# A change to a kernel

A Trainium2 kernel in raw Bass. Each change is traced through the code before it is run; then its result is given, and at the end why.

## The inputs

From the reference program:

~~~python
D_MODEL = 1024
BATCH = 1
SEQ = 256
DEPTH = 2
HEAD_DIM = 64
A_WIDTH = D_MODEL // 2
A_HEADS = A_WIDTH // HEAD_DIM
DILATED_BRANCHES = ((128, 1), (512, 4), (2048, 16))
BLOCK = 128
B_WIDTH = D_MODEL // 2
B_GROUPS = 4
B_GROUP_CH = B_WIDTH // B_GROUPS
CHUNK = 128
C_WIDTH = D_MODEL // 2
CONV_WIDTH = 31
D_WIDTH = D_MODEL // 2
D_HEADS = D_WIDTH // HEAD_DIM
N_BUCKETS = 32
MAX_DISTANCE = 2048
N_GROUPS = 4
EXPERTS_PER_GROUP = 4
N_EXPERTS = N_GROUPS * EXPERTS_PER_GROUP
EXPERT_TOP_K = 2
D_EXPERT = D_MODEL // 2
EPS = 1e-6
NEG = -1e30
N_EVEN = (DEPTH + 1) // 2
N_ODD = DEPTH // 2
DEPTH_2 = 1
GRID_W = 64
D_A = D_MODEL
A_BLOCKS = 16
A_BW = D_A // A_BLOCKS
CONV_W = 4
RG_C = 8.0
N_HEADS = 16
D_B = N_HEADS * HEAD_DIM
WIN_R = 8
WIN_C = 16
IN_SPLITS = (D_A, D_A, D_B, D_B, D_B, D_B, D_MODEL, D_MODEL)
IN_COLS = sum(IN_SPLITS)
_drawn_inputs = setup_inputs
def setup_inputs(seed=0):
    out = dict(first_inputs(seed))
    for name, value in second_inputs(seed + 1).items():
        if name != "x":
            out[name + "_2"] = value
    return out
def setup_inputs(seed=0):
    import zlib
    import numpy as np
    out = dict(_drawn_inputs(seed))
    spreads = {}
    factors = {'ev_gmlp_ln_g': 3.842,
     'ev_gmlp_ln_b': 8.0,
     'ev_b_s': 2.827,
     'od_b_dw': 7.937,
     'od_conv_ln_g': 2.678,
     'od_conv_ln_b': 8.0,
     'moe_b_group': 8.0,
     'moe_b_router': 8.0,
     'g_pre_2': 3.391,
     'b_r_f_2': 50.764,
     'b_i_f_2': 29.635,
     'b_r_b_2': 59.419,
     'b_i_b_2': 29.833,
     'rpb_2': 8.0,
     'g_final_2': 8.53,
     'conv_b_2': 4.234}
    for name, (base, spread) in spreads.items():
        noise = np.random.default_rng([zlib.crc32(name.encode()), seed]).standard_normal(out[name].shape)
        drawn = base * np.exp(spread * noise) if base else spread * noise
        out[name] = __import__('jax').numpy.asarray(drawn.astype(out[name].dtype))
    for name, factor in factors.items():
        out[name] = (out[name] * factor).astype(out[name].dtype)
    return out
~~~

## The kernel

This version passes the check below. Parts that the changes do not touch are left out, as marked.

~~~python
from contextlib import ExitStack
import numpy as np
import concourse.bass as bass
from concourse import mybir
F32 = mybir.dt.float32
BF16 = mybir.dt.bfloat16
I32 = mybir.dt.int32
ALU = mybir.AluOpType
ACT = mybir.ActivationFunctionType
AX = mybir.AxisListType.X
P = 128
D = 1024
# ... lines 13 to 35 left out
K_ID, K_GE, K_LT, K_ONE, K_NEG, K_NAM, K_IOTA, K_W = 0, 128, 256, 384, 512, 640, 704, 832
# ... lines 37 to 92 left out
def program(nc, a, out):
    ctx = ExitStack()
    with ctx:
        named = {}
        def sem(name):
            if name not in named:
                named[name] = ctx.enter_context(nc.semaphore(name))
            return named[name]
        def sb(name, shape, dt=F32):
# ... lines 102 to 125 left out
        ps = [ctx.enter_context(nc.psum_tensor(f"bank{n}", [P, 512], F32)) for n in range(8)]
# ... lines 127 to 194 left out
        ident = kc[:, K_ID:K_ID + P]
        ge = kc[:, K_GE:K_GE + P]
        lt = kc[:, K_LT:K_LT + P]
        ones = kc[:, K_ONE:K_ONE + P]
# ... lines 199 to 306 left out
        def _(sp):
# ... lines 308 to 351 left out
        def _(pe):
# ... lines 353 to 392 left out
                if t:
                    mm.then_inc(unit_done if b else bank_full[k0], 1)
            def quarter_by_token(name, lhs, q):
                b, part = divmod(q, 2)
                if q == 0:
                    held[name] = weights()
                k0 = bank_of(name, b)
                for k in range(4 * part, 4 * part + 4):
                    mm = pe.matmul(ps[k0][:, :], lhs[:, k, b * P:(b + 1) * P], held[name][:, k, :],
                                   start=(k == 0), stop=(k == KT - 1))
                if part:
                    mm.then_inc(unit_done if b else bank_full[k0], 1)
            def by_token(name, lhs, middle=lambda: None, order=range(KT), arrived=lambda b, k: None):
                w = weights()
                for b in range(TT):
                    if b:
                        middle()
                    k0 = bank_of(name, b)
                    for i, k in enumerate(order):
                        arrived(b, k)
                        mm = pe.matmul(ps[k0][:, :], lhs[:, k, b * P:(b + 1) * P], w[:, k, :],
                                       start=(i == 0), stop=(i == KT - 1))
                    mm.then_inc(unit_done if b else bank_full[k0], 1)
            def group_main(group, parts=range(4)):
                bank, side = group_bank(group), group // 6
                for r in parts:
                    if r == 0 and group in (0, 6):
                        pe.wait_ge(sem("setup_ready"), 4 if group else 1)
                    elif r == 0:
                        pe.wait_ge(sem("ada_ready"), 4 * group)
                    w = weights(2048)
                    for k in (2 * r, 2 * r + 1):
                        for g in range(4):
                            mm = pe.matmul(bank[32 * g:32 * g + 32, :], c_rep[:, side, k, :],
                                           w[:, k % 2, 512 * g:512 * g + 512], start=(k == 0), stop=(k == KT - 1),
                                           tile_position=(0, 32 * g))
                    mm.then_inc(unit_done, 1)
            def group_whole(group, last):
                pe.wait_ge(sem("ada_ready"), 4 * group)
                pe.wait_ge(sem("modulation_summed"), summed_at(unit_of[f"ada{last}"]))
                part = sum_of(last)
                for g in range(4):
                    mm = pe.matmul(group_bank(group)[32 * g:32 * g + 32, :], ones[:, 0:32],
# ... lines 436 to 441 stand in the diff
                for c in range(4):
                    mm = pe.matmul(ps[4][:, 4 * c:4 * c + 4], part[:, c * P:(c + 1) * P], one_of_32,
                                   start=True, stop=True)
                mm.then_inc(sem("ada_cols_full"), 1)
            def last_columns():
                pe.wait_ge(sem("ada_ready"), 28)
                for n in (28, 29):
                    pe.wait_ge(sem("modulation_summed"), summed_at(unit_of[f"ada{n}"]))
                    part = sum_of(n)
                    for c in range(4):
                        o = 4 * (n - 28) + c
                        mm = pe.matmul(ps[4][:, o:o + 1], part[:, c * P:(c + 1) * P], ones[:, 0:1],
                                       start=True, stop=True)
                mm.then_inc(sem("ada_cols_full"), 1)
            def gate_row(name, b):
                if b == 0:
                    pe.wait_ge(sem("diag_ready"), "BD".index(name[-1]) + 1)
                k0 = bank_of(name, b)
                pe.matmul(ps[k0][:, :], ones, gate_diag[:, b * 512:(b + 1) * 512], start=True, stop=True)\
                  .then_inc(bank_full[k0], 1)
            def turn_x():
                pe.wait_ge(sem("xn_ready_act"), 1)
                pe.wait_ge(sem("xn_ready_dve"), 1)
                for b in range(4):
                    for k in (2 * b, 2 * b + 1):
                        for t in range(TT):
                            o = (k % 2) * S + t * P
                            mm = pe.transpose(ps[b][:, o:o + P], xn[:, t, k * P:(k + 1) * P], ident)
                    mm.then_inc(sem("turned"), 1)
            def turn_half(r, t, part):
                for k in range(4 * part, 4 * part + 4):
                    mm = pe.transpose(turned_bank(r, t, part)[:, k % 4 * P:k % 4 * P + P],
                                      xn[:, t, k * P:(k + 1) * P], ident)
                return mm
            def turn_tile(r, t):
                no = r - 1
                pe.wait_ge(sem("xn_dve"), 2 * no + t + 1)
                if t == 1:
                    pe.wait_ge(sem("xn_act"), no + 1)
                for part in range(2):
                    turn_half(r, t, part).then_inc(sem("tile_turned"), 1)
            def state_there(r):
                def arrived(k):
                    if r == 0:
                        engine, n = ("dve" if k % 4 >= 2 else "act"), 2 * (k // 4) + (k % 2 if k else 1)
                    else:
                        engine, n = ("act", k) if k < 4 else ("dve", k - 4)
                    pe.wait_ge(sem(f"hT_{engine}"), 4 * r + n + 1)
                return arrived
            def turn_rows(which, blocks):
                rows_wait(pe, which)
                for n, rows in blocks:
                    mm = pe.transpose(ps[5][:, n * P:n * P + rows], stage[0:rows, n, :], ident[0:rows, 0:rows])
                mm.then_inc(sem("cv_full"), 1)
            pe.wait_ge(sem("kc_loaded"), 16)
            turn_rows("urgent", ((0, P),))
            group_main(0, (0,))
            pe.wait_ge(sem("onehot_loaded"), 32)
            pe.wait_ge(sem("constants_ready"), 1)
            pe.matmul(ps[7][0:8, 0:384], rel_ext[0:64, :], onehot[0:64, :], start=True, stop=True)\
              .then_inc(sem("setup_full"), 1)
# ... lines 503 to 508 stand in the diff
            mm.then_inc(sem("setup_full"), 1)
# ... lines 510 to 515 stand in the diff
                ks, qs = ([v[64 * half:64 * half + 64, p, :] for half in range(2)] for v in (kT, qT))
                for half in range(2):
                    pe.matmul(ps[6 + half][:, 0:S], qs[half][:, P:S], ks[half], start=True, stop=True)
                for half in range(2):
                    pe.matmul(ps[6 + half][:, S:S + P], qs[half][:, 0:P], ks[half][:, 0:P], start=True, stop=True)\
                      .then_inc(sem("scores_full"), 1)
            def stick_scores(p):
                pe.wait_ge(sem("o_taken"), 8 if p < 3 else 10)
                banks = [stick_bank(2 * p + half) for half in range(2)]
                ks, qs = ([v[64 * half:64 * half + 64, p, :] for half in range(2)] for v in (kT, qT))
                for half in range(2):
                    pe.matmul(banks[half][:, 0:S], ks[half][:, 0:P], qs[half], start=True, stop=True)
                for half in range(2):
                    pe.matmul(banks[half][:, S:S + P], ks[half][:, P:S], qs[half][:, P:S], start=False, stop=True,
                              skip_group_check=True).then_inc(sem("scores_full"), 1)
            def stick_sums(p):
                for h in (2 * p, 2 * p + 1):
                    pe.wait_ge(sem("probs_ready"), 8 + h + 1)
                    sp_h, bank = sp_sb[:, h % 4, :], stick_bank(h)
                    pe.matmul(bank[:, 0:S], neg_ge, sp_h[:, 0:S], start=False, stop=True, skip_group_check=True)
                    pe.matmul(bank[:, S:S + P], neg_ge, sp_h[:, S:S + P], start=False, stop=True,
                              skip_group_check=True)
                    pe.matmul(bank[:, P:S], neg_ones, sp_h[:, S:S + P], start=False, stop=True,
                              skip_group_check=True).then_inc(sem("probsT_full"), 1)
            def stick_values(p):
                pe.wait_ge(sem("probsT_ready"), 8 + 2 * p + 2)
                bank = stick_bank(2 * p)
                outs = [bank[64 * half:64 * half + 64, 0:S] for half in range(2)]
                vs = [v_tok[:, :, 64 * (2 * p + half):64 * (2 * p + half) + 64] for half in range(2)]
                for half in range(2):
                    pe.matmul(outs[half], vs[half][:, 0, :], att_sb[:, half, 0:S], start=True, stop=True)
                for half in range(2):
                    mm = pe.matmul(outs[half][:, P:S], vs[half][:, 1, :], att_sb[:, half, S:S + P], start=False, stop=True,
                                   skip_group_check=True)
                mm.then_inc(sem("o_full"), 2)
            def pair_scores(p):
                if p:
                    pe.wait_ge(sem("max_ready"), 8 + 2 * p)
                for t in range(TT):
                    for half in range(2):
                        q, k = (v[64 * half:64 * half + 64, p % 4, :] for v in (qT, kT))
                        mm = pe.matmul(ps[6 + half][:, t * S:(t + 1) * S], q[:, t * P:(t + 1) * P], k,
                                       start=True, stop=True)
                        if t:
                            mm.then_inc(sem("scores_full"), 1)
            def turn_near(h):
# ... lines 562 to 567 left out
                for m, blk in enumerate((p[:, 0:P], p[:, S:S + P], p[:, P:S], p[:, S + P:2 * S])):
                    mm = pe.transpose(ps[5][:, m * P:(m + 1) * P], blk, ident)
                mm.then_inc(sem("probsT_full"), 1)
            def pair_values(p):
# ... lines 572 to 575 left out
                        c = 64 * (2 * p % 8 + half)
                        mm = pe.matmul(ps[4][64 * half:64 * half + 64, 0:S], v_tok[:, t, c:c + 64],
                                       near_prT[half][:, t * S:(t + 1) * S], start=(t == 0), stop=(t == TT - 1),
                                       skip_group_check=True)
                mm.then_inc(sem("o_full"), 2)
            def turn(h):
                pe.wait_ge(sem("probs_ready"), h + 1)
                if h % 2:
                    pe.wait_ge(sem("probsT_ready"), h)
                elif h:
                    pe.wait_ge(sem("o_taken"), h)
                p = pr[:, h % 2, :]
                for m, blk in enumerate((p[:, S:S + P], p[:, 0:P], p[:, P:S])):
                    mm = pe.transpose(ps[5][:, m * P:(m + 1) * P], blk, ident)
                mm.then_inc(sem("probsT_full"), 1)
            def values(p):
                pe.wait_ge(sem("probsT_ready"), 2 * p + 2)
                outs = [ps[5][64 * half:64 * half + 64, 0:S] for half in range(2)]
                vs = [v_tok[:, :, 64 * (2 * p + half):64 * (2 * p + half) + 64] for half in range(2)]
                for half in range(2):
                    pe.matmul(outs[half], vs[half][:, 0, :], dilated_prT[half][:, 0:S], start=True, stop=True)
                for half in range(2):
                    mm = pe.matmul(outs[half][:, P:S], vs[half][:, 1, :], dilated_prT[half][:, S:S + P], start=False,
                                   stop=True, skip_group_check=True)
                mm.then_inc(sem("o_full"), 2)
            def experts(layer):
                first = moe_start[layer]
                gate = ("gateB", "gateD")[layer]
                pe.wait_ge(sem("rw_loaded"), 16 * 7 * (layer + 1))
                group = ROUTED_GROUPS[layer]
                pe.wait_ge(sem("ada_ready"), 4 * group)
                for r in range(2):
                    for g in range(4):
                        state_there(2 * layer + 1)(4 * r + g)
                        mm = pe.matmul(ps[4][32 * g:32 * g + 32, 0:S], rw[:, 4 * r + g, :], hT[:, 4 * r + g, :],
                                       start=(r == 0), stop=(r == 1), tile_position=(0, 32 * g))
                mm.then_inc(sem("routing_sums_full"), 1)
                gate_row(gate, 0)
                pe.wait_ge(sem("constants_ready"), 2 * layer + 2)
                pe.wait_ge(sem("routed"), 4 * layer + 1)
                for t in range(TT):
                    mm = pe.matmul(ps[4][:, S + 20 * t:S + 20 * t + 20], logit_parts[:, t * P:(t + 1) * P], sel,
                                   start=True, stop=True)
                mm.then_inc(sem("routing_sums_full"), 1)
# ... lines 620 to 625 stand in the diff
                pe.matmul(ps[4][:, 400:416], ones, mask[:, 0, :], start=True, stop=False)
                pe.matmul(ps[4][:, 400:416], lt, mask[:, 1, :], start=False, stop=True)
                pe.matmul(ps[4][:, 416:432], ones, mask[:, 0, :], start=True, stop=False)
                pe.matmul(ps[4][:, 416:432], ones, mask[:, 1, :], start=False, stop=True)\
                  .then_inc(sem("routing_sums_full"), 1)
                group_main(group, (3,))
                def left_over():
                    pe.wait_ge(sem("ada_part_taken"), copied_at(group))
                    pe.wait_ge(sem("routed"), 4 * layer + 4)
                    pe.matmul(ps[5][:, 480:512], ones, rt[:, 576:608], start=True, stop=True)\
                      .then_inc(sem("over_full"), 1)
                def clear_sums():
                    taken(pe, gate)
                    pe.wait_ge(sem("constants_ready"), 2 * layer + 3)
                    zero = hidT[:, 0:2, :].rearrange("p a b -> p (a b)").bitcast(BF16)
                    for b in range(4):
                        mm = pe.matmul(ps[b][:, :], zero[:, 0:P], zero, start=True, stop=True, skip_group_check=True)
                def landed(m, j):
                    n = first + m
                    pe.wait_ge(loaded[n % RING], (j + (n // RING + 1)) * 16)
                done = PAIRS * layer
                def gather(j):
                    pe.wait_ge(sem("pick_ready"), j + (done + 1))
                    for b in range(2):
                        for k in range(4 * b, 4 * b + 4):
                            for t in range(TT):
                                mm = pe.matmul(ps[6 + b][:, (k % 4) * P:(k % 4 + 1) * P],
                                               xn[:, t, k * P:(k + 1) * P], pick[:, t, :],
                                               start=(t == 0), stop=(t == TT - 1))
                        mm.then_inc(sem("gather_full"), 1)
                def by_split(what, which, emit, order, ahead=None, first_uneven=None):
                    name = {n: f"{what}_{n}_of_{layer}" for n in ("rare", 1, 3, 2, "done")}
                    def usual():
                        with nc.body(name[2], valid_engines=[pe.engine]):
                            emit(2)
                            leaves = pe.br(name["done"])
                            if ahead is not None:
                                leaves.branch_hint(ahead)
                    def uneven(n):
                        with nc.body(name[n], valid_engines=[pe.engine]):
                            if n == 1 and first_uneven is not None:
                                here = first_uneven
                            else:
                                here = pe.mark_branch_hint_location()
# ... lines 670 to 683 left out
                def chunks(bank, lhs, k, m0, cut, n, start, stop):
                    s0 = (first + m0) % RING
                    for g in range(CHUNKS):
                        col, e = CHUNK * g, int(g >= n)
                        mm = pe.matmul(bank[col:col + CHUNK, :], lhs[:, k, col:col + CHUNK], ring[:, (s0 + e) % RING, cut],
                                       start=start, stop=stop, tile_position=(0, col))
                    return mm
                def gate_up(j, n):
                    pe.wait_ge(sem("x_cur_act"), j + (done + 1))
                    for bank, m0 in ((4, 0), (5, 2)):
                        landed(m0, j)
                        landed(m0 + 1, j)
                        for k in range(KT):
                            if bank == 4 and k == 4:
                                pe.wait_ge(sem("x_cur_dve"), j + (done + 1))
                            mm = chunks(ps[bank], x_cur, k, m0, slice(k * 512, k * 512 + 512), n,
# ... lines 700 to 714 left out
                def turn_hid(j):
                    pe.wait_ge(sem("hid_ready"), j + (done + 1))
                    for f in range(4):
                        mm = pe.transpose(ps[4][:, f * P:(f + 1) * P], hid.rearrange("p (a f) -> p f a", f=4)[:, f, :],
                                          ident)
                    mm.then_inc(sem("hidT_full"), 1)
                def turn_weights(j):
                    pe.wait_ge(sem("pick_g_ready"), j + (done + 1))
                    for t in range(TT):
                        mm = pe.transpose(ps[5][:, t * P:(t + 1) * P], pick_g[:, t, :], ident)
                    mm.then_inc(sem("gT_full"), 1)
                    pe.wait_ge(sem("late_ready"), layer + 1)
                    pe.reg_load(split_reg, split[0:1, layer, bass.ds(j + 1, 1)])
                    landed(4, j)
                    landed(5, j)
                    with pe.If(j < PAIRS - 1):
                        pe.wait_ge(sem("x_cur_act"), j + (done + 2))
                        pe.wait_ge(sem("x_cur_dve"), j + (done + 2))
                def down(j, n):
                    pe.wait_ge(sem("hidT_ready"), j + (done + 1))
                    for half in range(2):
                        for f in range(4):
                            mm = chunks(ps[6 + half], hidT, f, 4,
                                        slice(f * D + half * 512, f * D + half * 512 + 512), n,
                                        f == 0, f == 3)
                        if half == 0:
                            mm.then_inc(sem("down_full"), 1)
                        else:
                            mm.then_inc(unit_done, 2)
                clear_sums()
                pe.wait_ge(sem("pick_ready"), done + 1)
                pe.reg_load(split_reg, split[0:1, layer, 0:1])
                gather(0)
                left_over()
                with pe.Fori(0, PAIRS) as j:
                    which = pe.snap(split_reg)
                    pe.reg_alu(uneven_reg, split_reg, 1, ALU.bitwise_and)
                    ahead = pe.mark_branch_hint_location(uneven_reg)
                    later = []
                    by_split("gate_up", which, lambda n: gate_up(j, n), "usual first", ahead)
                    with pe.If(j > 0):
                        results(j - 1)
                    with pe.If(j < PAIRS - 1):
                        gather(j + 1)
                    turn_hid(j)
                    with pe.If(j > 0):
                        scatter(j - 1)
                    turn_weights(j)
                    by_split("down", which, lambda n: down(j, n), "usual first")
                    pe.wait_ge(sem("g_cur_ready"), j + (done + 1))
                group_columns(group)
                results(PAIRS - 1)
                scatter(PAIRS - 1)
                unit[0] = first + 6 * PAIRS
# ... lines 769 to 774 stand in the diff
                with nc.body(f"late_pe{layer}", valid_engines=[pe.engine]):
                    left_over_tokens(layer)
                nc.switch_bb(f"on_pe{layer}")
            def left_over_tokens(layer):
                r = 2 * layer + 2
                pe.wait_ge(sem("x_half"), 4 * r)
                pe.wait_ge(sem("ada_ready"), 4 * ROUTED_GROUPS[layer] + 4)
                late_experts(layer)
                pe.wait_ge(sem(f"late_xn{layer}"), 1)
                for t in range(TT):
                    for part in range(2):
                        mm = turn_half(r, t, part)
                mm.then_inc(sem(f"late_turned{layer}"), 1)
                pe.br(f"on_pe{layer}")
            def late_experts(layer):
                with pe.Fori(0, LATE) as j:
                    there = pe.value_load(late[0:1, layer, 0, bass.ds(j, 1)], min_val=0, max_val=1)
                    with pe.If(there > 0):
                        for m, w in enumerate(o_w[:2]):
                            pe.wait_ge(sem(f"o_loaded{layer}{m}"), j * 16 + 16)
                            wv = w.rearrange("p (k c) -> p k c", c=512)
                            for c in range(4):
                                for k in range(KT):
                                    mm = pe.matmul(ps[2 * m + c // 2][:, (c % 2) * S:(c % 2) * S + S],
                                                   wv[:, k, c * P:(c + 1) * P], hT[:, k, :],
                                                   start=(k == 0), stop=(k == KT - 1))
                        mm.then_inc(sem(f"o_hid_full{layer}"), 1)
                        pe.wait_ge(sem(f"o_hid_ready{layer}"), j + 1)
                        pe.wait_ge(sem(f"o_loaded{layer}2"), j * 16 + 16)
                        wv = o_w[2].rearrange("p (f c) -> p f c", c=D)
                        for t in range(TT):
                            for half in range(2):
                                for f in range(4):
                                    mm = pe.matmul(ps[4 + 2 * t + half][:, :], o_hidT[:, f, t * P:(t + 1) * P],
                                                   wv[:, f, half * 512:(half + 1) * 512],
                                                   start=(f == 0), stop=(f == 3))
                        mm.then_inc(sem(f"o_y_full{layer}"), 1)
                        pe.wait_ge(sem(f"o_y_taken{layer}"), j + 1)
            by_channel("ev0", hT, arrived=state_there(0))
            pe.wait_ge(sem("cv_ready"), 2)
            turn_rows("taps", ((2, 124), (3, 32)))
            by_channel("ev1", hT)
            def first_dilated():
                for name in ("ev0", "ev1"):
# ... lines 819 to 870 left out
            def mixed_products(r, near_there, far_sem, far_count, group):
# ... lines 872 to 875 left out
                def product(bank, tokens, w, start, done):
                    for k in range(4):
                        mm = pe.matmul(ps[bank][:, :], tokens[:, k, :], w[:, k, :], start=(start and k == 0), stop=(k == 3),
# ... lines 879 to 909 left out
            def late_products():
                near, far = slice(4, 8), slice(0, 4)
                def product(bank, tokens, w, start, done, by=1):
                    for k in range(4):
                        mm = pe.matmul(bank[:, :], tokens[:, k, :], w[:, k, :], start=(start and k == 0), stop=(k == 3),
# ... lines 915 to 949 left out
            def first_scores():
# ... lines 951 to 956 left out
                for ct in range(4):
                    mm = pe.matmul(ps[4][:, S:2 * S], ones, cacc[:, ct, :], start=(ct == 0), stop=(ct == 3))
# ... lines 959 to 968 left out
            for ct in range(4):
                mm = pe.matmul(ps[2][:, S:2 * S], ones, csq[:, ct, :], start=(ct == 0), stop=(ct == 3))
# ... lines 971 to 1048 left out
            def output_products():
                first_cols, last_cols = weights(), weights()
                def product(bank, tokens, w, start=True):
                    for k in range(4):
                        mm = pe.matmul(bank[:, :], tokens[:, k, :], w[:, k, :], start=(start and k == 0), stop=(k == 3),
# ... lines 1054 to 1074 left out
        def _(act):
# ... lines 1076 to 1083 left out
            act.preload_act_table(ACT.Silu)
            def cond(n, c0):
                return act.activation(c_rep[:, n, :, :], bc(cv[:, c0:c0 + KT].unsqueeze(2), [P, KT, 32]), ACT.Silu)
# ... lines 1087 to 1193 left out
            def softplus_log(h):
                b = h % 4
                act.wait_ge(sem("abs_ready"), h + 1)
                step(act.activation(e_sb[:, b, :], e_sb[:, b, :], ACT.Exp))
                step.wait()
                act.activation(e_sb[:, b, :], e_sb[:, b, :], ACT.Ln, bias=1.0).then_inc(sem("log_ready"), 1)
# ... lines 1200 to 1203 left out
            def stick_out(p):
                act.wait_ge(sem("o_full"), 8 + 2 * p + 2)
                act.copy(oT[:, 4 + p, :], stick_bank(2 * p)[:, 0:S]).then_inc(sem("o_taken"), 2)
# ... lines 1207 to 1213 left out
            def pair_out(p):
                act.wait_ge(sem("o_full"), 16 + 2 * p + 2)
                act.copy(oT[:, p, :], ps[4][:, 0:S]).then_inc(sem("o_taken"), 2)
            def dilated_out(p):
                act.wait_ge(sem("o_full"), 2 * p + 2)
                act.copy(oT[:, p, :], ps[5][:, 0:S]).then_inc(sem("o_taken"), 2)
            def early_diagonals(name):
# ... lines 1221 to 1223 left out
                for k in range(KT):
                    ins = act.activation(gate_diag[:, k * P:(k + 1) * P], ident, ACT.Copy,
# ... lines 1226 to 1230 left out
            def experts(layer):
# ... lines 1232 to 1249 left out
                def pair(j, last=False):
                    act.wait_ge(unit_done, j * 6 + done_at(first + 1))
                    act.activation(silu_g, ps[4][:, :], ACT.Silu).then_inc(sem("silu_ready"), 1)
# ... lines 1253 to 1265 left out
            def late_experts(layer):
                with act.Fori(0, LATE) as j:
                    there = act.value_load(late[0:1, layer, 0, bass.ds(j, 1)], min_val=0, max_val=1)
                    with act.If(there > 0):
                        act.wait_ge(sem(f"o_hid_full{layer}"), j + 1)
                        for b in range(2):
                            ins = act.activation(o_silu[:, 2 * b:2 * b + 2, :],
                                                 ps[b][:, :].rearrange("p (a b) -> p a b", b=S), ACT.Silu)
                        ins.then_inc(sem(f"o_silu_ready{layer}"), 1)
            def left_over_tokens(layer):
                act.preload_act_table(ACT.Silu)
                late_experts(layer)
                act.preload_act_table(ACT.Sqrt)
# ... lines 1279 to 1321 left out
                    group_copy(1)
                    root(small[:, MV + 4:MV + 6], "ms_ready", "root_ready", 2)
                if p == 2:
                    both("ev3", uT, ACT.Gelu_apprx_tanh)
            def routed_norm(r):
                no = r - 1
                act.preload_act_table(ACT.Sqrt)
                halves = ((0, 1), (0, 0), (1, 0)) if r == 1 else ((1, 0), (0, 0), (0, 1))
                for n, (t, h) in enumerate(halves):
                    act.wait_ge(sem("x_half"), 4 * no + n + 1)
                    square_half(t, h, mix_squares)
                    if (t, h) == (0, r // 2):
                        act.wait_ge(sem("x_sum"), 4 * no + n + 1)
                        tile_root(0, no, sq(0, h))
                act.wait_ge(sem("x_half"), 4 * no + 4)
                square_half(1, 1, mix_squares)
                act.wait_ge(sem("x_sum"), 4 * no + 4)
                tile_root(1, no, sq(1, 1))
                second_tile(r)
                for t in range(TT):
                    tile_out(r, t)
                act.preload_act_table(ACT.Exp)
            act.wait_ge(sem("gmlp_ready"), 2)
            early_diagonals("gateB")
            routed_norm(1)
            experts(0)
            act.preload_act_table(ACT.Sqrt)
            some = late_flag(0)
            state_norm(2)
            go_on(0, some)
            for t in range(TT):
                tile_out(2, t)
            both("od0", aT)
            both("od1", glT, ACT.Tanh, 0.5)
            act.preload_act_table_set("natural_log_exp_and_others")
            both("od2", qT, scale=0.125)
            group_copy(4)
            both("od3", kT)
            group_copy(5)
            for h in range(3):
                softplus_log(h)
            take("od4", 0, v_tok[:, 0, :])
            softplus_log(3)
            take("od4", 1, v_tok[:, 1, :])
# ... lines 1366 to 1385 stand in the diff
                                     bias=cv[:, CV_LNB + ct:CV_LNB + ct + 1], scale=cv[:, CV_LNG + ct:CV_LNG + ct + 1])
            ins.then_inc(sem("conv_ready"), 1)
            early_diagonals("gateD")
            routed_norm(3)
            act.dma_start(fn_bc, a["final_norm_g"].partition_broadcast(P)).then_inc(sem("last_gains_loaded"), 16)
            experts(1)
            act.preload_act_table(ACT.Sqrt)
            some = late_flag(1)
            state_norm(4)
            go_on(1, some)
            for t in range(TT):
                tile_out(4, t)
            root(small[:, RSTD:RSTD + 2], "ms_ready", "root_ready", 4)
            for i, name in enumerate(("in0", "in1")):
                for b in range(2):
                    c = 4 * i + 2 * b
                    take(name, b, xa_raw[:, c:c + 2, 2:2 + S])
            both("in4", qT, scale=0.125)
            both("in6", kT)
            tokens("in8", v_tok)
            def half_tanh(name, dst, signal=None):
                for b in range(2):
                    if signal is None:
                        take(name, b, dst[:, 2 * b:2 * b + 2, :], ACT.Tanh, 0.5)
                        continue
                    src, _ = full_at(act, name, b)
                    act.activation(dst[:, 2 * b:2 * b + 2, :], src[:, :].rearrange("p (a b) -> p a b", b=S),
                                   ACT.Tanh, scale=0.5).then_inc(sem(signal), 1)
            def recurrence(ct, way):
                n = 2 * ct + way
                act.wait_ge(sem("rg_gates_full"), 2 * ct + 2)
                if ct:
                    act.wait_ge(sem("rg_scanned"), n - 1)
                t, t_i = rg_t[way], rg_ti[way]
                hr, hi = 16 + 16 * way + ct, 24 + 16 * way + ct
                step(act.activation(t, ps[4][:, way * S:way * S + S], ACT.Tanh, scale=0.5, bias=rgc[:, hr:hr + 1]))
                act.activation(t_i, ps[5][:, way * S:way * S + S], ACT.Tanh, scale=0.5, bias=rgc[:, hi:hi + 1])\
                   .then_inc(sem("rg_gates_taken"), 1)
                step.wait()
                c = 8 * way + ct
                step(act.activation(rg_decay[way], t, ACT.Exp, scale=rgt[:, c:c + 1], bias=rgt[:, c:c + 1]))
                step(act.activation(t, t, ACT.Tanh, scale=rgc[:, c:c + 1], bias=rgc[:, c:c + 1]))
            def recurrence_roots():
                step.wait()
                for way in range(2):
                    act.activation(rg_root[way], rg_t[way], ACT.Sqrt).then_inc(sem("rg_root_ready"), 1)
            def evict(name):
# ... lines 1433 to 1446 left out
                if name == "in9":
                    act.wait_ge(sem("o_full"), 16 + 8)
# ... lines 1449 to 1485 left out
            act.preload_act_table(ACT.Sqrt)
# ... lines 1487 to 1502 left out
        def _(dve):
# ... lines 1504 to 1717 left out
            def score_max(kind, ahead=0):
# ... lines 1719 to 1723 left out
                bank, p = ps[6 + n % 2], pr[:, n % 2, :]
# ... lines 1725 to 1736 left out
                for m, (cut, n_row, bias) in enumerate(both):
                    step(ttr(by_row(p[:, cut], n_row), by_row(bank[:, cut], n_row), bias, ALU.add, ALU.max, -3e38,
# ... lines 1739 to 1788 left out
            def late_list(layer):
# ... lines 1790 to 1792 left out
                step(dve.tensor_tensor_scan(place, ones[:, 0:EXPERTS], has, 0.0, ALU.mult, ALU.add))
# ... lines 1794 to 2134 left out
            def times_gate_row(tmp, bank, half, read, count):
                dve.tensor_tensor(tmp, bank[:, :], gate_bc[:, half * 512:half * 512 + 512], ALU.mult).then_inc(read, 1)
# ... lines 2137 to 2144 left out
            def routing_constants():
                step(dve.tensor_tensor(sel, ident[:, 0:20], ident[:, 32:52], ALU.add))
                for g in (2, 3):
                    step.wait()
                    ins = dve.tensor_tensor(sel, sel, ident[:, 32 * g:32 * g + 20], ALU.add)
# ... lines 2150 to 2192 left out
            def routed_norm(r, beside_products):
# ... lines 2194 to 2201 left out
                bank = ps[2 * (n % 2)]
                step(dve.tensor_tensor(t0, bank[:, :], gate_bc[:, 512:1024], ALU.mult))
                times_gate_row(t1, bank, 0, sem("product_added"), 2 + 1)
# ... lines 2205 to 2452 left out
            def add_product(t, h, bank, done=False):
                dve.wait_ge(sem("product_added"), n_added[0])
                v = half_of(x, t, h)
                ins = dve.tensor_tensor(v, v, bank[:, :], ALU.add)
# ... lines 2457 to 2535 left out
        def _(pool):
            step = Steps(pool, "pool_steps")
            sent = Steps(pool, "pool_sent", 16)
            def load_router(layer):
                with nc.allow_non_contiguous_dma(reason="rows of four logits"):
                    srcs = [a["moe_w_group"][layer]] + [a["moe_w_router"][layer, g] for g in range(4)]
                    for n, src in enumerate(srcs):
                        pool.dma_start(rw[:, :, 4 * n:4 * n + 4], src.rearrange("(p k) g -> p k g", p=P))\
                           .then_inc(sem("rw_loaded"), 16)
                pool.dma_start(rb[:, 0:4], a["moe_b_group"][layer].partition_broadcast(P))\
                   .then_inc(sem("rw_loaded"), 16)
                pool.dma_start(rb[:, 4:20], a["moe_b_router"][layer].rearrange("g e -> (g e)").partition_broadcast(P))\
                   .then_inc(sem("rw_loaded"), 16)
# ... lines 2549 to 2562 left out
            load_router(0)
# ... lines 2564 to 2591 left out
                    which = late[0:1, layer, 1, bass.ds(j, 1)] if not isinstance(j, int) else late[0:1, layer, 1, 0:1]
                    expert = pool.value_load(which, min_val=0, max_val=EXPERTS - 1)
                    for m, w in enumerate((a["moe_w_gate"], a["moe_w_up"], a["moe_w_down"])):
                        order = "e (k p) c -> p (e k) c" if m == 2 else "e (p k) c -> p (e k) c"
                        src = w[layer][bass.ds(expert, 1)].rearrange(order, p=P)
                        pool.dma_start(o_w[m].rearrange("p (k c) -> p k c", c=src.shape[2]), src)\
                            .then_inc(sem(f"o_loaded{layer}{m}"), 16)
                there = pool.value_load(late[0:1, layer, 0, 0:1], min_val=0, max_val=1)
                with pool.If(there > 0):
                    load(0)
                with pool.Fori(1, LATE) as j:
                    there = pool.value_load(late[0:1, layer, 0, bass.ds(j, 1)], min_val=0, max_val=1)
                    with pool.If(there > 0):
                        pool.wait_ge(sem(f"o_y_taken{layer}"), j)
                        load(j)
            def load_bias(pair):
                with nc.allow_non_contiguous_dma(reason="one row per query"):
                    for half, h in ((0, 0), (0, 1), (1, 0), (1, 1)):
                        src = bass.AP(rpb_dram.tensor, (2 * pair + h) * 7 * P + (1 - half) * P + 1,
                                      [[1, GRID], [P, 6], [1, GRID]])
                        dst = bias_n[64 * half:64 * half + 64, pair % 2, h, :].rearrange("p (i c) -> p i c", c=GRID)
                        pool.dma_start(dst, src).then_inc(sem(f"bias_n_loaded{pair % 2}"), 16)
            def load_gates(ct):
                for s_, name in enumerate(("w_r_f_2", "w_i_f_2", "w_r_b_2", "w_i_b_2")):
                    for half in range(2):
                        p0 = 64 * (half if s_ % 2 == 0 else 1 - half)
                        pool.dma_start(rg_w[p0:p0 + 64, ct % 2, s_, :], a[name][0, 2 * ct + half])\
                            .then_inc(sem(f"rg_w_loaded{ct % 2}"), 16)
            def turn_channels(ct):
                for p0 in (0, 64):
                    pool.dma_start(xc_turned[p0:p0 + 64, ct % 2, :], xc[64 - p0:P - p0, ct, :])\
                        .then_inc(sem(f"xc_turned_loaded{ct % 2}"), 16)
            pool.wait_ge(sem("ada_ready"), 8)
            broadcast_gate(0, mod[:, 16:24])
            affine_by_row(0)
            pool.wait_ge(sem("ada_ready"), 12)
            step(pool.memset(rpb_pad[0:16, :, :], 0.0))
            step.wait()
            with nc.allow_non_contiguous_dma(reason="short rows"):
                sent(pool.dma_start(rpb_pad[0:16, :, 48:79], a["rpb_2"][0, :, 4:11, :]))
            sent.wait()
            turned_row = bass.AP(rpb_pad.tensor, rpb_pad.offset + P - 1, [[rpb_pad.ap[0][0], 16], [P, 7], [-1, P]])
            step(pool.tensor_copy(rpb_back[0:16, :, :], turned_row))
            step.wait()
# ... lines 2636 to 2643 stand in the diff
                load_bias(n)
                load_gates(n)
            affine_by_row(1)
            overflow(1)
            pool.wait_ge(sem("xc_ready"), 1)
            for n in range(2):
                turn_channels(n)
            pool.wait_ge(sem("half_gate_ready"), 1)
            broadcast_gate(2, half_gate[:, :])
            for h in range(12):
                if h % 2 == 0:
                    pool.wait_ge(sem("max_ready"), 8 + h + 2)
                    load_bias(h // 2 + 2)
                if h < KT - 2:
                    pool.wait_ge(sem("rg_gates_full"), 2 * h + 2)
                    load_gates(h + 2)
                    turn_channels(h + 2)
_INS = ["x", "c", "rel_bias", "norm1_g", "norm2_g", "w_ada", "b_ada", "ev_w_in", "ev_w_out", "ev_gmlp_ln_g",
        "ev_gmlp_ln_b", "ev_w_s", "ev_b_s", "od_w_in", "od_w_out", "od_w_dw", "od_b_dw", "od_conv_ln_g",
        "od_conv_ln_b", "moe_w_group", "moe_b_group", "moe_w_router", "moe_b_router", "moe_w_gate", "moe_w_up",
        "moe_w_down", "final_norm_g", "c_2", "g_pre_2", "w_c_2", "b_c_2", "w_in_2", "conv_w_2", "conv_b_2",
        "w_r_f_2", "b_r_f_2", "w_i_f_2", "b_i_f_2", "lam_f_2", "w_r_b_2", "b_r_b_2", "w_i_b_2", "b_i_b_2",
        "lam_b_2", "rpb_2", "w_pa_2", "w_pb_2", "w_o_2", "g_final_2"]
def kernel(**inputs):
    import concourse.bacc as bacc
    from concourse.bass_utils import run_bass_kernel_spmd
    nc = bacc.Bacc("TRN2", target_bir_lowering=False, num_devices=1)
    main, early, onehot = tables()
    arrays = {name: np.ascontiguousarray(inputs[name]) for name in _INS}
    arrays |= {"k_main": main, "k_early": early, "k_onehot": onehot}
    sent, aps = {}, {}
    for name, v in arrays.items():
        sent[f"in_{name}"] = v
        aps[name] = nc.dram_tensor(f"in_{name}", v.shape, mybir.dt.from_np(v.dtype), kind="ExternalInput").ap()
    out = nc.dram_tensor("out_0", (1, S, D), F32, kind="ExternalOutput").ap()
    program(nc, aps, out)
    r = run_bass_kernel_spmd(nc, [sent], core_ids=[0])
    return r.results[0]["out_0"]
~~~

## The check

Each version is built for the chip and then run in the instruction-level simulator with its race detector on. The run must end, and the outputs must be finite and agree with the reference within bounds. A version can fail by a data race, a semaphore race, a deadlock, NaN or inf, wrong values, a read of memory that it has not written, or a refusal by the build. The simulator fills memory that was never written with NaN and refuses most reads of bytes that still belong to an earlier tile.

## Change 1, to the kernel above

~~~diff
--- before.py
+++ after.py
@@ -436,6 +436,9 @@
                                    part[:, 512 * g:512 * g + 512], start=True, stop=True, tile_position=(0, 32 * g))
                 mm.then_inc(sem("group_whole"), 1)
             one_of_32 = ident.rearrange("p (g r) -> p r g", r=32)[:, 0, :]
+            def keep_going(times, bank=4):
+                for _ in range(times):
+                    pe.matmul(ps[bank][:, 384:512], ones, ident, start=True, stop=True)
             def group_columns(group):
                 part = group_part(group)
                 pe.wait_ge(sem("ada_part_taken"), copied_at(group))
@@ -503,6 +506,7 @@
             group_main(0, (1,))
             turn_rows("norms", ((1, 116),))
             group_main(0, (2,))
+            keep_going(6, 6)
             pe.wait_ge(sem("ws_loaded"), 16)
             for g in range(4):
                 mm = pe.transpose(ps[6][:, g * P:(g + 1) * P], ws_raw[:, g, :], ident)
@@ -510,6 +514,7 @@
             turn_x()
             group_main(0, (3,))
             group_columns(0)
+            keep_going(6, 7)
             def scores(p):
                 if p:
                     pe.wait_ge(sem("max_ready"), 2 * p)
@@ -620,6 +625,7 @@
                 gate_row(gate, 1)
                 group_main(group, (2,))
                 pe.addr_align(256, 1, 0)
+                keep_going(6)
                 pe.wait_ge(sem("routed"), 4 * layer + 3)
                 mask = rt[:, 512:512 + 32].rearrange("p (t e) -> p t e", e=EXPERTS)
                 pe.matmul(ps[4][:, 384:400], lt, mask[:, 0, :], start=True, stop=True)
@@ -769,6 +775,7 @@
             def state_turned(layer):
                 r = 2 * layer + 2
                 pe.addr_align(256, 0, 0)
+                keep_going((5, 13)[layer])
                 for t in range(TT):
                     turn_tile(r, t)
                 pe.br_cond(pe.snap(split_reg) > 0, f"late_pe{layer}", f"on_pe{layer}")
@@ -1366,20 +1373,25 @@
             act.wait_ge(sem("conv_steps"), 2)
             act.activation(csq[:, :, :], cacc[:, :, :], ACT.Square).then_inc(sem("conv_ready"), 1)
             for p in range(4):
+                if p == 3:
+                    act.wait_ge(sem("o_full"), 8 + 2 * 2 + 2)
                 for h in (2 * p, 2 * p + 1):
                     stick_exp(h)
                 if p < 2:
                     softplus_log(2 * p + 4)
-                stick_out(p)
+                if p == 1:
+                    softplus_log(7)
                 if p == 3:
-                    act.preload_act_table(ACT.Silu)
-                if p < 2:
-                    softplus_log(2 * p + 5)
-                if p == 2:
+                    stick_out(2)
                     act.wait_ge(sem("ms_ready"), 3)
                     step(act.activation(crs, crs, ACT.Ln))
                     step.wait()
                     act.activation(crs, crs, ACT.Exp, scale=-0.5).then_inc(sem("root_ready"), 1)
+                if p != 2:
+                    stick_out(p)
+                if p == 0:
+                    softplus_log(5)
+            act.preload_act_table(ACT.Silu)
             act.wait_ge(sem("conv_steps"), 3)
             for ct in range(4):
                 ins = act.activation(oT[:, ct, :], cacc[:, ct, :], ACT.Silu,
@@ -2636,8 +2648,8 @@
             pool.dma_start(rpb_dram, rpb_back[0:16, :, :]).then_inc(sem("rpb_sent"), 16)
             pool.wait_ge(sem("rpb_sent"), 16)
             pool.wait_ge(sem("rb_used"), 1)
+            load_router(1)
             overflow(0)
-            load_router(1)
             pool.wait_ge(sem("ada_ready"), 20)
             broadcast_gate(1, mod[:, 64:72])
             for n in range(2):
~~~

### Trace

1. The hunks, in order.
 - H1 defines `keep_going(times, bank=4)`: single fp32 matmuls of `ones` by `ident` into `ps[bank][:, 384:512]`, `start=True, stop=True`, with no wait and no increment.
 - H2 calls `keep_going(6, 6)` after `group_main(0, (2,))`, before the `ws_loaded` wait: bank 6.
 - H3 calls `keep_going(6, 7)` after `group_columns(0)`: bank 7.
 - H4 calls `keep_going(6)` in `experts`, before `routed` reaches `4*layer+3`: bank 4.
 - H5 calls `keep_going((5, 13)[layer])` in `state_turned`, before the turn tiles: bank 4.
 - H6 reorders `softplus_log`, `stick_out`, the `crs` root and the Silu preload on ScalarE, and adds a wait for `o_full` 14.
 - H7 moves `load_router(1)` before `overflow(0)` on the gpsimd queue: `rw`, `rb`, `rw_loaded`.

2. H1, legality. `ones` is `kc[:, 384:512]` and `ident` is `kc[:, 0:128]`, both [128, 128] fp32 in SBUF. The output is 128 partitions by 128 columns, 512 bytes inside one 2 KiB bank. The Trainium skill's PSUM page allows this shape. The same page warns that a first matmul clears the written bits of the whole bank over the quadrants it touches. So no accumulation group may be open in the chosen bank.

3. H2, bank 6. Is group 0 accumulating there, with parts 0 to 2 done and part 3 to come? The next lines transpose `ws_raw` into `ps[6][:, g * P:(g + 1) * P]` for g = 0..3, covering all 512 columns before `group_main(0, (3,))`. An open group in bank 6 would be destroyed by those lines already, so group 0 lies elsewhere. The fillers write 384:512, and the g = 3 transpose overwrites the same columns later on the same engine, in order. No earlier use of bank 6 is printed: `turn_rows` writes `ps[5]` and the bias product writes `ps[7]`.

4. H2, the operands. Is `ones` loaded? `pe.wait_ge(sem("kc_loaded"), 16)` precedes, and so do `onehot_loaded` 32 and `constants_ready` 1. `ident` is read by `turn_rows("urgent", ...)` under the first. Whether one DMA fills all of `kc` is in the lines left out, and two tables, `k_main` and `k_early`, exist. This stays a small open risk.

5. H3, bank 7. The bias product wrote `ps[7][0:8, 0:384]` and incremented `setup_full` to 1. Its reader is not printed. The fillers touch columns 384:512, so no value is lost, but the PSUM page counts any two engines in one bank and quadrant at one time as a collision. Between the product and the fillers, PE waits for `ws_loaded`, for both `xn_ready` semaphores in `turn_x`, and in `group_columns(0)` for `ada_part_taken`. A reader released at `setup_full` 1 has the whole norm of x and the part copy to finish in. Which engine reads, and whether its program order ties the read to one of those waits, is left out. The printed lines show no overlap.

6. H4, bank 4, layer 0. The two logits matmuls write `ps[4][:, 256:276]` and `[:, 276:296]` and increment `routing_sums_full`. Then come `gate_row(gate, 1)` (512 columns, another bank), eight matmuls of `group_main(group, (2,))`, and the fillers. Can the logits still be being read? The waits that PE meets in between are for weights, plus any inside `bank_of`. The one that proves the reading finished, `routed` 3, now comes after the fillers. So no printed semaphore orders the logits read before the fillers. The bytes are disjoint (256:296 against 384:512), so a collision needs overlap in time. The read covers 40 columns and can start at the increment; PE first runs one 512-column fp32 product and eight more. Overlap is unlikely, but the semaphores do not exclude it.

7. H4, the written bits. The earlier groups in bank 4 (`start=(r == 0), stop=(r == 1)`, then the logits) are closed. The mask products start fresh: 384:400, 400:416 and 416:432 after `routed` 3 replace the filler values. Columns 432:512 keep filler results; the next printed bank-4 users in `experts`, gate_up and `turn_hid`, write their own columns. The open group of `group_main(group, ...)` cannot be in bank 4, since the logits' `start=True` would already have cleared it.

8. H5, bank 4. The last printed users are the pair loop's `turn_hid` and then `group_columns(group)`, which writes columns 0:16 and increments `ada_cols_full`. `results(PAIRS - 1)` and `scatter(PAIRS - 1)` follow before `state_turned`. The fillers use 384:512 again, so the column copy is disjoint, with the results and scatter work between. The scatter sums lie in banks 0 to 3, the ones that `clear_sums` zeroes, so they lose no bits. The later tile turns or late products start their own groups. `split_reg` is not touched by a matmul, so the branch is unchanged.

9. H6, the new order by hand.
 - p = 0: exp 0, 1; log 4; out 0; log 5, as before.
 - p = 1: exp 2, 3; log 6; log 7; out 1 (formerly out 1, then log 7).
 - p = 2: exp 4, 5 only.
 - p = 3: wait `o_full` 14; exp 6, 7; out 2; root; out 3; then the preload.
 Each head's log and each out occurs once, and `o_taken` still rises in the order 0, 1, 2, 3.

10. Does log 7 before out 1 close a cycle? Log 7 waits `abs_ready` 8, which needs the scores of pair 3. `stick_scores(3)` waits `o_taken` 10, that is 8 plus the 2 of out 0, which is issued at p = 0. `stick_values(1)` needs `probsT_ready` 12, from exp 2 and 3, before log 7. Out 1 is not needed by either. This closes.

11. Does exp 6 overwrite `att_sb` early? `stick_values` reads `att_sb[:, half, ...]`, two slots. The old guard for slots 0 and 1 at p = 3 was the wait in `stick_out(2)`: `8 + 2 * 2 + 2` = 14. The new explicit wait is for 14 too, before exp 6. For exp 4, out 1 still waits for 12 first. For exp 2, out 0 waits for 10. The guard that moved with `stick_out(2)` has been put back.

12. Does delaying out 2 or the root starve exp 6? `stick_sums(3)` waits `probs_ready` 15 and 16, fed by logs 6 and 7, both issued at p = 1. No `o_taken` above 10 is asked for by the printed stick functions. `root_ready` 3 now comes after exp 6 and 7; a VectorE wait for it ahead of the last heads' `probs_ready` would hang, but that order is left out. Out 2 reads a bank that pair 3 should not reuse, since pair 3 waits only for out 0. The `ps[2][:, S:2 * S]` sums feed before the root, and their relation to `stick_bank(4)` is left out as well.

13. H7. `rw` and `rb` are overwritten after `pool.wait_ge(sem("rb_used"), 1)`, which still precedes. The bias `rb` applies to logits, which come after PE's reads of `rw`, so that wait also covers `rw`. PE's layer-0 wait of 112 on `rw_loaded` has passed by then, so the 7 new increments cannot satisfy it early; layer 1 waits for 224. `overflow(0)` prints no access of `rw`, `rb` or `rw_loaded`. This closes.

14. Weighing. The most exposed new access is the H4 filler in bank 4: disjoint columns, separated from the logits read by nine matmuls but by no printed semaphore. H3 and H5 are the same kind with longer gaps, and a bank conflict there would be the first failure. The ScalarE reorder keeps its buffer guard for exp 6 through `act.wait_ge(sem("o_full"), 8 + 2 * 2 + 2)`, and the router load keeps `rb_used`. Nothing printed fails on every schedule, so a pass is forecast, with a bank conflict as the main alternative.

Verdict before the run: it passes the check (chance of passing: 69 in 100).

### Result

The version failed with a data race.

~~~text
PsumBankConflict: PSUM bank conflict (core 0): PE WRITE(bank4) and the earlier DVE READ(bank4) both use PSUM bank 4, partitions 0-31, and nothing orders them: the earlier instruction is DVE instruction #210 and engine PE is only synchronized with DVE instructions through #207.
Prior Instruction I-4837 : DVE TENSOR_TENSOR_REDUCE_ADD_MAX out=[dt.float32@arena_set+6164:[[22528, 128], [1, 4]], dt.float32@arena_set+6255:[[22528, 128], [1, 1]]] in=[dt.float32@bank4_set+276:[[512, 128], [1, 4]], dt.float32@rb_set:[[20, 128], [1, 4]], -300000000000000000000000000000000000000, 1] isa_opcode=174 verify=True op_name=TENSOR_TENSOR_REDUCE_ADD_MAX rd1_en=True subdim=0 shape=CustomDveShape.TTSS imm2=0.0 row=1 perf_max=0 stateful=False 
Current Instruction I-806 :  PE Matmult out=[dt.float32@bank4_set+384:[[512, 128], [1, 128]]] in=[dt.float32@kc_set:[[836, 128], [1, 128]], dt.float32@kc_set+384:[[836, 128], [1, 128]]] start_tensor_calc=True stop_tensor_calc=True tile_size=(128, 128) tile_position=(0, 0) 
~~~

## Trying a fix

Step 6 found it: PE's write at `bank4_set+384` is H4's `keep_going(6)`, and the DVE read at 276 is the second logits block. PE is ordered only through DVE #207, not #210. Step 8 notes H5's similar column read; both fillers need an idle bank.

~~~diff
--- before.py
+++ after.py
@@ -626,5 +626,5 @@
                 group_main(group, (2,))
                 pe.addr_align(256, 1, 0)
-                keep_going(6)
+                keep_going(6, 6)
                 pe.wait_ge(sem("routed"), 4 * layer + 3)
                 mask = rt[:, 512:512 + 32].rearrange("p (t e) -> p t e", e=EXPERTS)
@@ -776,5 +776,5 @@
                 r = 2 * layer + 2
                 pe.addr_align(256, 0, 0)
-                keep_going((5, 13)[layer])
+                keep_going((5, 13)[layer], 6)
                 for t in range(TT):
                     turn_tile(r, t)
~~~

Bank 6 is next written by `gather(0)` after H4, and `state_there` has already awaited every part of the state. At H5 `results(PAIRS - 1)` likely proves the down sums taken, since `gather(j + 1)` relies on it. The risks are a left-out earlier reader of bank 6, `group_bank(group)` naming bank 6, and a second fault in the ScalarE reorder. The `left_over` wait before writing bank 5 suggests the group lies there. Chance of passing: 79 in 100.

The patched version passed the check.

The run confirms that the pair in bank 4 is gone and that bank 6 raised no conflict; the patched version was not run on a chip. The patch cures the fault, keeps every filler and its count, and adds no wait. "Both fillers need an idle bank" is too strong: the H4 one could also stand below its `routed` wait. The H5 hunk was not tested alone, and choosing bank 6 rests partly on left-out lines.

## Why change 1 failed

The deciding rule is the Trainium skill's PSUM page, as the check applies it: two engines must be kept apart by bank and quadrant, not by address, so disjoint columns do not help.

Before the change, the next printed bank-4 write after the logits was the first mask product, behind `pe.wait_ge(sem("routed"), 4 * layer + 3)`.

By that page a chip raises `PSUM_COLLISION` and readers mostly get wrong data if the two overlap; nothing excludes it.

The trace in hindsight. Step 6 reached the exact pair and then discounted it. It closed on "Overlap is unlikely, but the semaphores do not exclude it", letting the nine matmuls in between (one from `gate_row`, eight from `group_main`) count for safety. That is a timing argument, while the check's race detector asks for an ordering edge. The position of the `routed` wait showed the gap before the run; that no wait inside `weights` or `bank_of`, which are left out, closes it is known from the message.

Step 14 repeated the error by treating an unordered bank access as merely "exposed". Its test, "Nothing printed fails on every schedule", is also the wrong one, since the detector needs only a pair that nothing orders.

Step 8 used the same unsound test for the `state_turned` filler: disjoint columns and work in between order nothing by themselves. No run shows whether that filler would have failed in bank 4. Step 5 leaned partly on a long gap too; its filler in bank 7 is unchanged in the patched version, which reports no fault there. The ScalarE and router steps are not contradicted by the pass, which keeps both hunks.

To carry over. When filler matmuls are added to a PSUM bank, find the last access, read or write, of that bank and quadrant by another engine and the PE wait that proves it finished; if that wait stands below the filler, disjoint columns and intervening matmuls do not order the pair. The other engine's next access must likewise be ordered after the filler.
